# Moving the first weight sum of each seven-product pair from an accumulating DMA to VectorE

A Trainium2 kernel in raw Bass, reviewed for correctness before it was run.

## The reference

~~~python
import math
import jax, jax.numpy as jnp
from jax import lax
import numpy as np
D_MODEL = 1024
BATCH = 1
SEQ = 256
DEPTH = 4
HEAD_DIM = 128
N_HEADS = D_MODEL // HEAD_DIM
N_DIFF_HEADS = D_MODEL // (2 * HEAD_DIM)
D_FF = 2816
ROPE_THETA = 500000.0
ROT_DIM = HEAD_DIM // 4
Q_BLOCK = 128
N_MIXERS = 3
EPS = 1e-6
NEG = -1e30
SB_NEG = -1e4
N_SB = (DEPTH + 2) // 3
N_DIFF = (DEPTH + 1) // 3
N_FOX = DEPTH // 3
kernel_name = "hybrid_sb_diff_fox_macaron"
F32 = jnp.float32
def rms_norm(x, g):
    xf = x.astype(F32)
    y = xf * lax.rsqrt(jnp.mean(xf * xf, axis=-1, keepdims=True) + EPS)
    return (y * g.astype(F32)).astype(x.dtype)
def swiglu(x, w_gate, w_up, w_down):
    return (jax.nn.silu(x @ w_gate) * (x @ w_up)) @ w_down
def partial_rope(x, pos):
    half = ROT_DIM // 2
    inv = ROPE_THETA ** (-jnp.arange(half, dtype=F32) * 2.0 / ROT_DIM)
    ang = pos.astype(F32)[:, None] * inv[None, :]
    cos = jnp.cos(ang)[None, :, None, :]
    sin = jnp.sin(ang)[None, :, None, :]
    xr = x[..., :ROT_DIM].astype(F32)
    x1, x2 = xr[..., :half], xr[..., half:]
    rot = jnp.concatenate([x1 * cos - x2 * sin, x2 * cos + x1 * sin], axis=-1).astype(x.dtype)
    return jnp.concatenate([rot, x[..., ROT_DIM:]], axis=-1)
def to_heads(t, n_heads):
    B, S, W = t.shape
    return t.reshape(B, S, n_heads, W // n_heads).transpose(0, 2, 1, 3)
def from_heads(t):
    B, H, S, d = t.shape
    return t.transpose(0, 2, 1, 3).reshape(B, S, H * d)
def block_mask(i, n_keys, strict):
    qpos = i * Q_BLOCK + jnp.arange(Q_BLOCK)
    kpos = jnp.arange(n_keys)
    if strict:
        return kpos[None, :] < qpos[:, None]
    return kpos[None, :] <= qpos[:, None]
def rev_excl_cumsum(a, n_kb):
    a4 = a.reshape(*a.shape[:-1], n_kb, Q_BLOCK)
    ar = jnp.arange(Q_BLOCK)
    upper = (ar[None, :] > ar[:, None]).astype(F32)
    within = jnp.einsum('...nc,dc->...nd', a4, upper)
    br = jnp.arange(n_kb)
    upper_b = (br[None, :] > br[:, None]).astype(F32)
    later_blocks = jnp.einsum('...n,mn->...m', jnp.sum(a4, axis=-1), upper_b)
    return (within + later_blocks[..., None]).reshape(a.shape)
def stick_breaking_attention(q, k, v):
    S = q.shape[2]
    scale = HEAD_DIM ** -0.5
    outs = []
    for i in range(S // Q_BLOCK):
        n_keys = (i + 1) * Q_BLOCK
        qb = q[:, :, i * Q_BLOCK:n_keys]
        z = jnp.einsum('bhqd,bhkd->bhqk', qb, k[:, :, :n_keys], preferred_element_type=F32) * scale
        z = jnp.where(block_mask(i, n_keys, strict=True), z, SB_NEG)
        log_one_minus = jax.nn.log_sigmoid(-z)
        w = jnp.exp(z + log_one_minus + rev_excl_cumsum(log_one_minus, i + 1))
        outs.append(jnp.einsum('bhqk,bhkd->bhqd', w.astype(v.dtype), v[:, :, :n_keys]))
    return jnp.concatenate(outs, axis=2)
def differential_attention(q, k, v, lam):
    B, H2, S, _ = q.shape
    Hd = H2 // 2
    scale = HEAD_DIM ** -0.5
    outs = []
    for i in range(S // Q_BLOCK):
        n_keys = (i + 1) * Q_BLOCK
        qb = q[:, :, i * Q_BLOCK:n_keys]
        s = jnp.einsum('bhqd,bhkd->bhqk', qb, k[:, :, :n_keys], preferred_element_type=F32) * scale
        s = jnp.where(block_mask(i, n_keys, strict=False), s, NEG)
        p = jax.nn.softmax(s, axis=-1).reshape(B, Hd, 2, Q_BLOCK, n_keys)
        a = p[:, :, 0] - lam * p[:, :, 1]
        outs.append(jnp.einsum('bhqk,bhkd->bhqd', a.astype(v.dtype), v[:, :, :n_keys]))
    return jnp.concatenate(outs, axis=2)
def forgetting_attention(q, k, v, log_f):
    S = q.shape[2]
    scale = HEAD_DIM ** -0.5
    c = jnp.cumsum(log_f.astype(F32), axis=-1)
    outs = []
    for i in range(S // Q_BLOCK):
        n_keys = (i + 1) * Q_BLOCK
        qb = q[:, :, i * Q_BLOCK:n_keys]
        s = jnp.einsum('bhqd,bhkd->bhqk', qb, k[:, :, :n_keys], preferred_element_type=F32) * scale
        s = s + c[:, :, i * Q_BLOCK:n_keys, None] - c[:, :, None, :n_keys]
        s = jnp.where(block_mask(i, n_keys, strict=False), s, NEG)
        p = jax.nn.softmax(s, axis=-1)
        outs.append(jnp.einsum('bhqk,bhkd->bhqd', p.astype(v.dtype), v[:, :, :n_keys]))
    return jnp.concatenate(outs, axis=2)
def setup_inputs(seed: int = 0) -> dict:
    key = jax.random.key(seed)
    ks = jax.random.split(key, 13)
    D, F = D_MODEL, D_FF
    x = jax.random.normal(ks[0], (BATCH, SEQ, D), F32)
    norm_g = 1.0 + 0.02 * jax.random.normal(ks[1], (DEPTH, 3, D), F32)
    final_g = 1.0 + 0.02 * jax.random.normal(ks[2], (D,), F32)
    ffn_w_gate = jax.random.normal(ks[3], (DEPTH, 2, D, F), F32) * D ** -0.5
    ffn_w_up = jax.random.normal(ks[4], (DEPTH, 2, D, F), F32) * D ** -0.5
    ffn_w_down = jax.random.normal(ks[5], (DEPTH, 2, F, D), F32) * F ** -0.5
    w_qkv = jax.random.normal(ks[6], (DEPTH, D, 3 * D), F32) * D ** -0.5
    w_o = jax.random.normal(ks[7], (DEPTH, D, D), F32) * D ** -0.5
    diff_lambda = 0.1 * jax.random.normal(ks[8], (N_DIFF, 4, HEAD_DIM), F32)
    diff_subln_g = 1.0 + 0.02 * jax.random.normal(ks[9], (N_DIFF, 2 * HEAD_DIM), F32)
    fox_w_f = jax.random.normal(ks[10], (N_FOX, D, N_HEADS), F32) * 0.5 * D ** -0.5
    fox_b_f = 2.0 + 0.1 * jax.random.normal(ks[11], (N_FOX, N_HEADS), F32)
    return {"x": x, "norm_g": norm_g, "final_g": final_g,
            "ffn_w_gate": ffn_w_gate, "ffn_w_up": ffn_w_up, "ffn_w_down": ffn_w_down,
            "w_qkv": w_qkv, "w_o": w_o,
            "diff_lambda": diff_lambda, "diff_subln_g": diff_subln_g,
            "fox_w_f": fox_w_f, "fox_b_f": fox_b_f}
def reference(x, norm_g, final_g, ffn_w_gate, ffn_w_up, ffn_w_down, w_qkv, w_o,
              diff_lambda, diff_subln_g, fox_w_f, fox_b_f):
    S = x.shape[1]
    pos = jnp.arange(S)
    for i in range(DEPTH):
        kind = i % N_MIXERS
        j = i // N_MIXERS
        x = x + 0.5 * swiglu(rms_norm(x, norm_g[i, 0]), ffn_w_gate[i, 0], ffn_w_up[i, 0], ffn_w_down[i, 0])
        h = rms_norm(x, norm_g[i, 1])
        q, k, v = jnp.split(h @ w_qkv[i], 3, axis=-1)
        if kind == 0:
            mix = from_heads(stick_breaking_attention(
                to_heads(q, N_HEADS), to_heads(k, N_HEADS), to_heads(v, N_HEADS)))
        elif kind == 1:
            B_, S_, _ = q.shape
            qh = partial_rope(q.reshape(B_, S_, 2 * N_DIFF_HEADS, HEAD_DIM), pos).transpose(0, 2, 1, 3)
            kh = partial_rope(k.reshape(B_, S_, 2 * N_DIFF_HEADS, HEAD_DIM), pos).transpose(0, 2, 1, 3)
            vh = to_heads(v, N_DIFF_HEADS)
            lam_init = 0.8 - 0.6 * math.exp(-0.3 * i)
            lp = diff_lambda[j].astype(F32)
            lam = jnp.exp(jnp.sum(lp[0] * lp[1])) - jnp.exp(jnp.sum(lp[2] * lp[3])) + lam_init
            o = differential_attention(qh, kh, vh, lam)
            o = rms_norm(o, diff_subln_g[j]) * (1.0 - lam_init)
            mix = from_heads(o)
        else:
            log_f = jax.nn.log_sigmoid((h @ fox_w_f[j] + fox_b_f[j]).astype(F32))
            mix = from_heads(forgetting_attention(
                to_heads(q, N_HEADS), to_heads(k, N_HEADS), to_heads(v, N_HEADS),
                log_f.transpose(0, 2, 1)))
        x = x + mix @ w_o[i]
        x = x + 0.5 * swiglu(rms_norm(x, norm_g[i, 2]), ffn_w_gate[i, 1], ffn_w_up[i, 1], ffn_w_down[i, 1])
    return rms_norm(x, final_g)
_drawn_inputs = setup_inputs
def setup_inputs(seed=0):
    import zlib
    import numpy as np
    out = dict(_drawn_inputs(seed))
    spreads = {}
    factors = {'final_g': 7.805, 'diff_subln_g': 14.876, 'fox_b_f': 31.064, 'fox_w_f': 8.0}
    for name, (base, spread) in spreads.items():
        noise = np.random.default_rng([zlib.crc32(name.encode()), seed]).standard_normal(out[name].shape)
        drawn = base * np.exp(spread * noise) if base else spread * noise
        out[name] = __import__('jax').numpy.asarray(drawn.astype(out[name].dtype))
    for name, factor in factors.items():
        out[name] = (out[name] * factor).astype(out[name].dtype)
    return out
~~~

## The kernel before

This version passed the check below.

Parts that the change does not touch are left out, as marked.

~~~python
import math
from contextlib import ExitStack
import numpy as np
import concourse.bass as bass
from concourse import mybir
F32 = mybir.dt.float32
F32R = mybir.dt.float32r
ALU = mybir.AluOpType
ACT = mybir.ActivationFunctionType
AX_X = mybir.AxisListType.X
P = 128
D, T, FF, DEPTH = 1024, 256, 2816, 4
HD = 128
DT = D // P
TB = T // P
COLS = 256
CHUNK = DT * COLS
HALF = CHUNK // 2
UNITS = FF // COLS
SEVEN = 2, 4, 7, 9
PLAIN = [s for s in range(UNITS) if s not in SEVEN and s - 1 not in SEVEN]
PAIRS = D // COLS
FFN_CHUNKS = 3 * UNITS + 3 * len(SEVEN)
ATT_CHUNKS = 4 * PAIRS
CHUNKS = DEPTH * (2 * FFN_CHUNKS + ATT_CHUNKS)
NORMS = 3 * DEPTH + 1
V_BANK = 2, 3, 2, 0
APART = 1, 2, 0, 3
BANKS = 4
HALF_D = D // 2
FIRST_KS = DT // 2
EARLY_LOADS = 20
CONSTS = 5
IDLE_TURNS = 20
IDLE_BETWEEN = 8
RAW = 5
DMA_SCRATCH = 4096
RING = 6
SCALE = HD ** -0.5
EPS = 1e-6
NEG = -1e30
TRI = T + P
ROWS = slice(0, P), slice(P, TRI)
STICK, DIFF, FOX = range(3)
KINDS = [i % 3 for i in range(DEPTH)]
LAM_INIT = 0.8 - 0.6 * math.exp(-0.3 * KINDS.index(DIFF))
ROT = 32
C_ONES, C_IDENT, C_LATER, C_CUM = 0, 128, 256, 384
C_STRICT_T, C_CAUSAL, C_COS, C_SIN = 640, 1024, 1408, 1664
C_END = 1920
HALVES_SWAPPED = [(i + ROT // 2) % ROT for i in range(ROT)]
ATT_ORDER = ([("v", 0), ("v", 1), ("q", 0), ("k", 0), ("v", 2), ("v", 3), ("q", 1), ("k", 1)]
             + [x for j in range(2, PAIRS) for x in (("q", j), ("k", j), ("o", j - 2))]
             + [("o", PAIRS - 2), ("o", PAIRS - 1)])
FORMS = "t3", "t2", "t4"
PARTS = "b11", "t1", "t2", "b21", "t3", "t4", "b22"
def chained(s):
    return s in SEVEN and s - 2 in SEVEN
def pair_order(s):
    if chained(s):
        return [("b11", s), ("t1", s), ("b21", s), ("down", s - 2), ("t2", s), ("b22", s), ("t3", s),
                ("down", s - 1), ("t4", s)]
    return [("b11", s), ("t1", s), ("t2", s), ("b21", s), ("t3", s), ("down", s - 1), ("t4", s), ("b22", s)]
def following(s):
    return SEVEN[SEVEN.index(s) + 1]
def part_count(s, what):
    return [part for part, unit in pair_order(s) if unit == s].index(what) + 1
# ... lines 68 to 83 left out
FFN_ORDER = ffn_order()
# ... lines 85 to 109 left out
            out.append((layer, 3 * layer + part, chunk, att, layer if att else ffn))
            chunk += ATT_CHUNKS if att else FFN_CHUNKS
            ffn += not att
    return out
SUMS, EXTRA = RAW, RAW + 1
def plan():
    uses, loads, users, places = [], [], [], {}
    for layer, n, c0, att, no in phases():
        order = ATT_ORDER if att else FFN_ORDER
        for w, (what, j) in enumerate(order, c0):
            p = no * len(SEVEN) + SEVEN.index(j) if what in PARTS else None
            if (what, j) == ("down", 0) and n % 3:
                loads.append(("b11", layer, n % 3, SEVEN[0], SUMS, ("pv", (layer + 1) * PAIRS)))
                loads.append(("b22", layer, n % 3, SEVEN[0], EXTRA, ("pv", (layer + 1) * PAIRS)))
            if (what, j) == ("top", 1) and n == 0:
                loads.append(("b11", 0, 0, SEVEN[0], SUMS, None))
                loads.append(("b22", 0, 0, SEVEN[0], EXTRA, None))
            if what == "t1":
                uses.append((what, no, j, SUMS, p + 1))
            elif what == "b22":
                uses.append((what, no, j, EXTRA, p + 1))
            elif what in FORMS:
                uses.append((what, no, j, *places[{"t2": "b11", "t3": "b12", "t4": "b21"}[what]]))
            else:
                uses.append((what, no, j, len(users) % RAW, len(users) // RAW + 1))
            for load in ("b12",) if what == "t1" else () if what in (*FORMS, "b22") else (what,):
                r = len(users)
                places[load] = r % RAW, r // RAW + 1
                loads.append((load, layer, n % 3, j, r % RAW, users[r - RAW] if r >= RAW else None))
                users.append(("form", len(FORMS) * (p + 1)) if load == "b11" else
                             ("lo", c0 + order.index(("t4", j)) + 1) if load == "b21" else
                             ("lo", c0 + order.index(("t3", j)) + 1) if load == "b12" else ("lo", w + 1))
            if n % 3 and layer < DEPTH - 1 and what == "down" and j in (UNITS - 3, UNITS - 2):
                load, place, last = ("b11", SUMS, "t1") if j == UNITS - 3 else ("b22", EXTRA, "b22")
                loads.append((load, layer + 1, 0, SEVEN[0], place, ("lo", c0 + order.index((last, SEVEN[-1])) + 1)))
            if what == "down" and chained(j + 2):
                loads.append(("b22", layer, n % 3, j + 2, EXTRA, ("lo", c0 + order.index(("b22", j)) + 1)))
            if what == "down" and j + 1 in SEVEN[:-1]:
                loads.append(("b11", layer, n % 3, following(j + 1), SUMS, ("lo", c0 + order.index(("t1", j + 1)) + 1)))
            if what == "t4" and j in SEVEN[:-1] and not chained(following(j)):
                loads.append(("b22", layer, n % 3, following(j), EXTRA, ("lo", c0 + order.index(("b22", j)) + 1)))
    return uses, loads
USES, LOADS = plan()
ADD_FROM = [i for i, load in enumerate(LOADS) if load[0] == "b12"]
LAST_SUM = [c for c, use in enumerate(USES) if use[0] == "t1"][-1]
def trunk(nc, stream, x_in, gains, consts, lam_in, subln_in, wf_in, bf_in, final_in, out):
    with ExitStack() as ctx:
        def sb(name, shape, dt=F32):
            return ctx.enter_context(nc.sbuf_tensor(name, shape, dt))
        def sem(name):
            return ctx.enter_context(nc.semaphore(name))
        with ExitStack() as attention_ctx:
            v = attention_ctx.enter_context(nc.sbuf_tensor("v", [P, TB, D], F32))
            q_t = attention_ctx.enter_context(nc.sbuf_tensor("q_t", [P, 2, T], F32))
            k_t = attention_ctx.enter_context(nc.sbuf_tensor("k_t", [P, 2, T], F32))
            w_t = attention_ctx.enter_context(nc.sbuf_tensor("w_t", [P, 2, TRI], F32))
            r_diag = attention_ctx.enter_context(nc.sbuf_tensor("r_diag", [P, T], F32))
# ... lines 167 to 175 left out
        with ExitStack() as form_ctx:
            scratch_r = form_ctx.enter_context(nc.sbuf_tensor("scratch_r", [P, 4, 2 * TRI], F32R))
            wide_r = form_ctx.enter_context(nc.sbuf_tensor("wide_r", [P, DT * TRI], F32R))
# ... lines 179 to 183 left out
        with ExitStack() as cst_ctx:
            cst_r = cst_ctx.enter_context(nc.sbuf_tensor("cst_r", [P, C_END], F32R))
# ... lines 186 to 212 left out
        acc = ctx.enter_context(nc.psum_tensor("acc", [P, 4, 512], F32))
        work = ctx.enter_context(nc.psum_tensor("work", [P, 4, 512], F32))
# ... lines 215 to 218 left out
        hi_ready = sem("hi_ready")
        lo_ready = sem("lo_ready")
        top_used = sem("top_used")
        acc_ready = sem("acc_ready")
        x_updated = sem("x_updated")
        turned_psum, turned_ready = sem("turned_psum"), sem("turned_ready")
        xg_hi_ready, xg_ready = sem("xg_hi_ready"), sem("xg_ready")
        squares_ready = sem("squares_ready")
        mean_ready, r_col_ready = sem("mean_ready"), sem("r_col_ready")
        r_diag_ready, r_row_psum, r_row_ready = sem("r_diag_ready"), sem("r_row_psum"), sem("r_row_ready")
        gu_psum = sem("gu_psum")
        b22_loaded, form_ready = sem("b22_loaded"), sem("form_ready")
        sums_loaded, t1_added = sem("sums_loaded"), sem("t1_added")
        minus_ready, r_neg_ready, final_loaded = sem("minus_ready"), sem("r_neg_ready"), sem("final_loaded")
        token_sums_ready, token_hi_ready, token_lo_ready = (
            sem("token_sums_ready"), sem("token_hi_ready"), sem("token_lo_ready"))
        part_psum, part_copied, pair_sums_ready = sem("part_psum"), sem("part_copied"), sem("pair_sums_ready")
        pair_silu_ready, pair_h_ready = sem("pair_silu_ready"), sem("pair_h_ready")
        silu_ready, h_ready, h_psum = sem("silu_ready"), sem("h_ready"), sem("h_psum")
        h_hi_ready, h_split = sem("h_hi_ready"), sem("h_split")
        down_used = sem("down_used")
        out_used = sem("out_used")
        v_psum, v_ready = sem("v_psum"), sem("v_ready")
        qk_psum, qk_ready = sem("qk_psum"), sem("qk_ready")
        rope_in = sem("rope_in")
# ... lines 244 to 290 left out
        cum_dram = nc.dram_tensor("cum_rows", (8, T), F32, kind="Internal").ap()
        both = lambda a: a.unsqueeze(1).broadcast_to([a.shape[0], 2, a.shape[1]])
        flat = lambda a: a.rearrange("p a b -> p (a b)")
        halves = lambda ap: ap.rearrange("p (h t) -> p h t", h=2)
        def raw_at(place):
            return raw[:, place, :] if place < RAW else extra[:, place - RAW, :]
        def token_sum(i):
# ... lines 298 to 312 left out
        def proj(w, c):
            return w[:, c % RING, :].rearrange("p (k n) -> p k n", k=DT)
        def down(w, c):
            return w[:, c % RING, :].rearrange("p (k n) -> p k n", k=2)
        def x_part(bank):
# ... lines 318 to 340 left out
        def slot_free(eng, c):
# ... lines 342 to 348 left out
            elif what == "top":
                eng.wait_ge(top_used, no * len(PLAIN) + PLAIN.index(j) + 1)
            elif what == "bottom":
                eng.wait_ge(gu_psum, (no * len(PLAIN) + PLAIN.index(j)) * TB + 2)
            elif what == "down":
                eng.wait_ge(down_used, no * (UNITS - 1) + j + 1)
            elif what in PARTS:
                eng.wait_ge(part_psum, (no * len(SEVEN) + SEVEN.index(j)) * len(PARTS) + part_count(j, what))
            elif what == "v":
                eng.wait_ge(v_psum, layer * PAIRS + j // 2 * 2 + 2)
            elif what == "o":
                eng.wait_ge(out_used, layer * (PAIRS - 1) + j + 1)
            else:
                eng.wait_ge(qk_psum, 2 * (layer * PAIRS + j) + (what == "k") + 1)
        block = ctx.enter_context(nc.Block())
        @block.sync
        def _(sp):
            def load(i):
                place, free = LOADS[i][4:]
                if free is not None:
                    sp.wait_ge({"lo": lo_ready, "form": form_ready, "pv": pv_psum}[free[0]], free[1])
                done = {EXTRA: b22_loaded, SUMS: sums_loaded}
                sp.dma_start(raw_at(place), stream[i]).then_inc(done[place] if place in done else raw_loaded[place], 16)
            for half in range(2):
                cols = slice(half * HALF_D, (half + 1) * HALF_D)
                sp.dma_start(x[:, :, cols], x_in[:, :, cols]).then_inc(x_loaded[half], 16)
                if half == 0:
                    sp.dma_start(gain[:], gains).then_inc(gain_loaded, 16)
            for i in range(1, RAW):
                load(i)
            sp.dma_start(cst[:, 0:C_IDENT], consts[:, 0:C_IDENT]).then_inc(ones_loaded, 16)
            for i in range(RAW, EARLY_LOADS):
                load(i)
            for tile, source in ((cst[:, C_LATER:], consts[:, C_LATER:]), (lam_q[:], lam_in), (subln[:], subln_in),
                                 (wf[:], wf_in), (bf[:], bf_in)):
                sp.dma_start(tile, source).then_inc(const_loaded, 16)
            for i in range(EARLY_LOADS, len(LOADS)):
                load(i)
            sp.wait_ge(lo_ready, LAST_SUM + 1)
            sp.dma_start(final_gain, final_in).then_inc(final_loaded, 16)
            for i, bank in enumerate(banks_of(NORMS - 1)):
                cols = slice(bank // TB * HALF_D, (bank // TB + 1) * HALF_D)
                if i == BANKS - 1:
                    sp.wait_ge(last_ready, 1)
                    sp.dma_start(out[:, bank % TB, cols], last_gained).then_inc(stored, 16)
                else:
                    sp.wait_ge(y_ready, i + 1)
                    sp.dma_start(out[:, bank % TB, cols], x_part(bank)).then_inc(stored, 16)
            sp.wait_ge(stored, 16 * BANKS)
        @block.gpsimd
        def _(pool):
            nc.gpsimd.memset(idle_in, 1.0).then_inc(idle_ready, 1)
            nc.gpsimd.memset(minus[:], -1.0).then_inc(minus_ready, 1)
            nc.gpsimd.memset(half_neg[:], -0.5).then_inc(const_ready, 1)
            pool.wait_ge(minus_ready, 1)
            pool.wait_ge(const_ready, 1)
            def first_weight_sums(no):
                for p in range(no * len(SEVEN), (no + 1) * len(SEVEN)):
                    pool.wait_ge(sums_loaded, 16 * (p + 1))
                    pool.dma_start(raw_at(SUMS), stream[ADD_FROM[p]], accum_op=ALU.add).then_inc(t1_added, 16)
            for n in range(NORMS - 1):
                pool.wait_ge(mean_ready, n + 1)
                nc.gpsimd.tensor_tensor(r_col[:, 0:1], mean[:, 0:1], half_neg[:, 0:1], ALU.pow)
                nc.gpsimd.tensor_tensor(r_col[:, 1:2], mean[:, 1:2], half_neg[:, 1:2], ALU.pow).then_inc(r_col_ready, 1)
                if n == 3 * KINDS.index(DIFF) + 1:
                    pool.wait_ge(ovar_ready, PAIRS)
                    nc.gpsimd.tensor_tensor(r_apart[:, 0:1], mean_apart[:, 0:1], half_neg[:, 0:1], ALU.pow)
                    nc.gpsimd.tensor_tensor(r_apart[:, 1:2], mean_apart[:, 1:2], half_neg[:, 1:2],
                                            ALU.pow).then_inc(r_apart_ready, 1)
                if n % 3 != 1:
                    pool.wait_ge(r_col_ready, n + 1)
                    nc.gpsimd.tensor_tensor(r_neg[:], r_col[:], minus[:], ALU.mult).then_inc(r_neg_ready, 1)
                    first_weight_sums(n // 3 * 2 + n % 3 // 2)
            for tb in range(TB):
                pool.wait_ge(mean_ready, NORMS + tb)
                nc.gpsimd.tensor_tensor(r_col[:, tb:tb + 1], mean[:, tb:tb + 1], half_neg[:, tb:tb + 1],
                                        ALU.pow).then_inc(r_col_ready, 1)
        @block.scalar
        def _(act):
            split = [0]
            own = [0]
            def own_step():
                own[0] += 1
                act.wait_ge(act_step, own[0])
            def hi(c):
                what, no, j, place, count = USES[c]
                if what == "t1":
                    act.wait_ge(t1_added, 16 * count)
                elif what in FORMS:
                    act.wait_ge(form_ready, (no * len(SEVEN) + SEVEN.index(j)) * len(FORMS) + FORMS.index(what) + 1)
                else:
                    act.wait_ge(b22_loaded if place == EXTRA else raw_loaded[place], 16 * count)
                slot_free(act, c)
                nc.scalar.activation(w_hi[:, c % RING, :], raw_at(place), ACT.Copy).then_inc(hi_ready, 1)
            def first_hi(half):
                if half == 0:
                    act.wait_ge(raw_half_loaded, 16)
                    nc.scalar.activation(w_hi[:, 0, 0:HALF], raw[:, 0, 0:HALF], ACT.Copy).then_inc(hi_half_ready, 1)
                else:
                    act.wait_ge(raw_loaded[0], 16)
                    nc.scalar.activation(w_hi[:, 0, HALF:], raw[:, 0, HALF:], ACT.Copy).then_inc(hi_ready, 1)
                    split[0] = 1
# ... lines 451 to 454 left out
            def ffn(layer, n, c0, _, f):
# ... lines 456 to 489 left out
                def pair_step(s):
                    p, q = f * len(SEVEN) + SEVEN.index(s), c0 + FFN_ORDER.index(("b11", s))
                    def seeded():
                        act.wait_ge(part_psum, len(PARTS) * p + part_count(s, "b11"))
                        if chained(s):
                            act.wait_ge(pair_h_ready, 4 * (p - 1) + block_count(s - 2, "c21"))
                        nc.scalar.activation(work[:, seed_bank(s), :], work[:, chain_bank(s), :],
                                             ACT.Copy).then_inc(part_copied, 1)
                    def fifth_copied():
                        act.wait_ge(part_psum, len(PARTS) * p + part_count(s, "t1"))
                        nc.scalar.activation(fifth_copy(s), work[:, 3, :], ACT.Copy).then_inc(part_copied, 1)
                    def sixth_copied():
                        act.wait_ge(part_psum, len(PARTS) * p + part_count(s, "t2"))
                        nc.scalar.activation(first_sum, work[:, chain_bank(s), :], ACT.Copy).then_inc(part_copied, 1)
                    def silu_11():
# ... lines 505 to 507 left out
                    def silu_21():
                        act.wait_ge(part_psum, len(PARTS) * p + part_count(s, "t4"))
                        nc.scalar.activation(pair_h[:], work[:, chain_bank(s), 0:COLS], ACT.Silu,
                                             scale=r_col[:, 1:2]).then_inc(pair_silu_ready, 1)
# ... lines 512 to 516 left out
                    def silu_22():
                        act.wait_ge(r_neg_ready, f + 1)
                        act.wait_ge(pair_sums_ready, 2 * p + sum_count("c22"))
                        place = fifth_copy(s)[:, 0:COLS]
                        nc.scalar.activation(place, place, ACT.Silu, scale=r_neg[:, 1:2]).then_inc(pair_silu_ready, 1)
                    seeded()
                    if chained(s):
# ... lines 524 to 560 left out
            def attention(layer, n, c0, _, kind):
# ... lines 562 to 609 left out
                def mix(b):
                    act.wait_ge(pv_psum, b + 1)
                    slot = 2 * (b % 2)
                    if kind != DIFF:
# ... lines 614 to 638 left out
                def exponentials(a):
                    act.wait_ge(scores_ready, a + 1)
                    if kind == STICK:
# ... lines 642 to 645 left out
                        nc.scalar.activation(s_c, s_b, ACT.Ln, bias=1.0).then_inc(exp_ready, 1)
                        act.wait_ge(stick_ready, KINDS[:layer].count(STICK) * PAIRS + a - first + 1)
                        nc.scalar.activation(s_c_hi, s_c, ACT.Copy).then_inc(stick_hi_ready, 1)
                    else:
# ... lines 650 to 711 left out
            for half in range(2):
                part = slice(half * HALF, (half + 1) * HALF)
                act.dma_start(raw[:, 0, part], stream[0, :, part]).then_inc(raw_loaded[0] if half else raw_half_loaded, 16)
            act.wait_ge(const_ready, 1)
            nc.scalar.activation(warm[:], half_neg[:, 0:1], ACT.Silu)
# ... lines 717 to 721 left out
        def _(dve):
            split = [0]
            own = [0]
            def done(ins):
                own[0] += 1
                ins.then_inc(dve_step, 1)
                dve.wait_ge(dve_step, own[0])
            def lo(c):
                place = USES[c][3]
                dve.wait_ge(hi_ready, c + 1)
                nc.vector.tensor_tensor(w_lo[:, c % RING, :], raw_at(place), w_hi[:, c % RING, :].bitcast(F32),
                                        ALU.subtract).then_inc(lo_ready, 1)
            def form(what, q):
                no, j = USES[q][1:3]
                p = no * len(SEVEN) + SEVEN.index(j)
                at = {part: q + i for i, (part, _) in enumerate(pair_order(j))}
                t2, t3, t4, b22 = (raw_at(USES[at[part]][3]) for part in ("t2", "t3", "t4", "b22"))
                if what == "t3":
                    dve.wait_ge(raw_loaded[USES[at["t3"]][3]], 16 * USES[at["t3"]][4])
                    dve.wait_ge(b22_loaded, 16 * (p + 1))
                    ins = nc.vector.tensor_tensor(t3, b22, t3, ALU.add)
                elif what == "t2":
                    dve.wait_ge(form_ready, len(FORMS) * p + 1)
                    dve.wait_ge(lo_ready, at["b11"] + 1)
                    ins = nc.vector.tensor_tensor(t2, t3, t2, ALU.add)
                else:
                    dve.wait_ge(form_ready, len(FORMS) * p + 2)
                    dve.wait_ge(lo_ready, at["b21"] + 1)
                    ins = nc.vector.tensor_tensor(t4, t4, t2, ALU.add)
                ins.then_inc(form_ready, 1)
            def first_lo(half):
                if half == 0:
                    dve.wait_ge(hi_half_ready, 1)
                    nc.vector.tensor_tensor(w_lo[:, 0, 0:HALF], raw[:, 0, 0:HALF], w_hi[:, 0, 0:HALF].bitcast(F32),
                                            ALU.subtract).then_inc(lo_half_ready, 1)
                else:
                    dve.wait_ge(hi_ready, 1)
                    nc.vector.tensor_tensor(w_lo[:, 0, HALF:], raw[:, 0, HALF:], w_hi[:, 0, HALF:].bitcast(F32),
                                            ALU.subtract).then_inc(lo_ready, 1)
                    split[0] = 1
            def split_to(c):
# ... lines 763 to 765 left out
            def norm_mean(n):
                dve.wait_ge(squares_ready, BANKS * (n + 1))
                nc.vector.scalar_tensor_tensor(out=mean[:], in0=sums[:, 0, :], scalar=EPS, in1=sums[:, 1, :],
                                               op0=ALU.add, op1=ALU.add).then_inc(mean_ready, 1)
            def norm_diag(n):
                dve.wait_ge(r_col_ready, n + 1)
# ... lines 772 to 778 left out
            def ffn(layer, n, c0, _, f):
# ... lines 780 to 815 left out
                def plain_step(s):
                    if s == 0:
                        dve.wait_ge(r_col_ready, n + 1)
                        gated(0, 0)
                        gated(0, 1)
                        if n:
                            early_token_sums()
                        late_token_sums()
                        split_to(c0 + 5)
                        return
                    q = c0 + FFN_ORDER.index(("b11", s + 1))
                    if s == 1:
                        token_sums_lo((0, 1))
                        hidden_lo(0)
                        token_sums_lo((2,))
                    else:
                        split_to(q - 1)
                        hidden_lo(s - 2)
                        hidden_lo(s - 1)
                    form("t3", q)
                    split_to(q)
                    form("t2", q)
                    split_to(q + 1)
                    gated(s, 0)
                    gated(s, 1)
                    split_to(q + 3)
                    if s > 1:
                        form("t4", q)
                    split_to(q + 4)
                    if s > 1:
# ... lines 846 to 848 left out
                def pair_steps(s):
                    p, q = f * len(SEVEN) + SEVEN.index(s), c0 + FFN_ORDER.index(("b11", s))
                    def sum_12():
                        dve.wait_ge(part_copied, 3 * p + 3)
                        dve.wait_ge(part_psum, len(PARTS) * p + part_count(s, "b22"))
                        nc.vector.tensor_tensor(first_sum, work[:, 3, :], first_sum, ALU.add).then_inc(pair_sums_ready, 1)
                    def sum_22():
                        dve.wait_ge(part_copied, 3 * p + 2)
                        dve.wait_ge(part_psum, len(PARTS) * p + part_count(s, "t3"))
                        place = fifth_copy(s)
                        nc.vector.tensor_tensor(place, work[:, chain_bank(s), :], place, ALU.add).then_inc(pair_sums_ready, 1)
                    def gate_11():
                        dve.wait_ge(pair_silu_ready, 4 * p + block_count(s, "c11"))
# ... lines 862 to 880 left out
                    def first_of_chain():
                        if s == SEVEN[0]:
                            hidden_lo(s - 1)
                        split_to(q + 5)
                        if s == SEVEN[0]:
                            token_sums_lo((3,))
                        split_to(q + 6)
                        gate_11()
                        sum_22()
                        split_to(q + 7)
                        split_to(q + 8)
                        gate_22()
                        split_to(q + 9)
                        form("t3", q + 8)
                        gate_21()
                        sum_12()
                        split_to(q + 10)
                        form("t2", q + 8)
                        gate_12()
                        hidden_lo(s)
                        split_to(q + 11)
                    def second_of_chain():
                        split_to(q + 4)
                        hidden_lo(s - 1)
                        gate_11()
# ... lines 906 to 924 left out
            def attention(layer, n, c0, _, kind):
# ... lines 926 to 963 left out
                def forget_bias():
# ... lines 965 to 967 left out
                    done(nc.vector.tensor_tensor(wide[:, :, P:TRI], by_head(causal[:, P:TRI]), cum_wide, ALU.subtract))
                def scale_qk(dst, bank, count, scale):
                    dve.wait_ge(qk_psum, count)
                    nc.vector.scalar_tensor_tensor(out=dst[:], in0=halves(work[:, bank, :]), scalar=scale,
                                                   in1=both(r_row[:]), op0=ALU.mult,
                                                   op1=ALU.mult).then_inc(rope_in if kind == DIFF else qk_ready, 1)
                def rotate(dst, k):
# ... lines 975 to 978 left out
                    done(nc.vector.tensor_tensor(turned, turned, both(sin), ALU.mult))
                    nc.vector.tensor_tensor(dst[0:ROT], dst[0:ROT], turned, ALU.add).then_inc(qk_ready, 1)
                def log_weights(b):
                    dve.wait_ge(mixed_psum, b + 1)
# ... lines 983 to 991 left out
                def sub_norm_mean(b):
                    dve.wait_ge(ovar_psum, b - first + 1)
                    nc.vector.tensor_scalar(scratch[:, 2, 0:T], work[:, 3, 0:T], 1.0 / COLS, EPS, ALU.mult,
                                            ALU.add).then_inc(ovar_ready, 1)
                def sub_norm(b):
                    dve.wait_ge(or_ready, b - first + 1)
# ... lines 998 to 1017 left out
                def apart_mean():
                    dve.wait_ge(ovar_psum, PAIRS)
                    nc.vector.tensor_scalar(mean_apart[:], work[:, 3, 0:TB], 1.0 / COLS, EPS, ALU.mult,
                                            ALU.add).then_inc(ovar_ready, 1)
                def early_update(i):
                    if i < BANKS - 1:
                        dve.wait_ge(acc_early, i + 1)
                    else:
                        dve.wait_ge(out_used, (layer + 1) * (PAIRS - 1))
                    nc.vector.tensor_tensor(x_part(i), acc[:, i, :], x_part(i), ALU.add).then_inc(x_early, 1)
                def mask(a):
                    j = a - first
                    dve.wait_ge(scores_psum, a + 1)
                    if kind == STICK:
                        nc.vector.tensor_tensor(s_a, attn, both(strict_t), ALU.add).then_inc(scores_ready, 1)
                        return
                    if kind == DIFF:
# ... lines 1035 to 1044 left out
                    done(ins)
                    nc.vector.tensor_scalar(neg_max[:], row_max[:], -1.0, None, ALU.mult).then_inc(scores_ready, 1)
                def normalise(a):
                    dve.wait_ge(exp_ready, a + 1)
                    if kind == STICK:
                        nc.vector.scalar_tensor_tensor(out=s_c, in0=s_a, scalar=0.0, in1=s_c, op0=ALU.max,
                                                       op1=ALU.add).then_inc(stick_ready, 1)
                        dve.wait_ge(stick_hi_ready, KINDS[:layer].count(STICK) * PAIRS + a - first + 1)
                        nc.vector.tensor_tensor(s_c_lo, s_c, s_c_hi.bitcast(F32), ALU.subtract).then_inc(mix_in, 1)
                        return
# ... lines 1055 to 1125 left out
            def update(n, i, scale):
                bank = banks_of(n)[i]
                dve.wait_ge(acc_ready, BANKS * (n - 1) + i + 1)
                if n == 3 * KINDS.index(DIFF) + 2:
                    dve.wait_ge(r_apart_ready, 1)
                    dve.wait_ge(x_early, i + 1)
                    nc.vector.scalar_tensor_tensor(out=x_part(bank), in0=work[:, APART[i], :],
                                                   scalar=r_apart[:, bank % TB:bank % TB + 1], in1=x_part(bank),
                                                   op0=ALU.mult, op1=ALU.add).then_inc(x_updated, 1)
                    return
                nc.vector.scalar_tensor_tensor(out=x_part(bank), in0=acc[:, bank, :], scalar=scale, in1=x_part(bank),
                                               op0=ALU.mult, op1=ALU.add).then_inc(x_updated, 1)
            def gained(n, bank):
                by_row = gain[:, n, bank // TB * FIRST_KS:(bank // TB + 1) * FIRST_KS]
# ... lines 1140 to 1187 left out
            def final_mean(tb):
                dve.wait_ge(squares_ready, BANKS * (NORMS - 1) + 2 * tb + 2)
                nc.vector.scalar_tensor_tensor(out=mean[:, tb:tb + 1], in0=sums[:, 0, tb:tb + 1], scalar=EPS,
                                               in1=sums[:, 1, tb:tb + 1], op0=ALU.add,
                                               op1=ALU.add).then_inc(mean_ready, 1)
            def final_output(tb, half):
                dve.wait_ge(r_col_ready, NORMS + tb)
# ... lines 1195 to 1209 left out
        def _(pe):
            def product(dst, a_hi, a_lo, b_hi, b_lo, start, stop, skip=False):
                nc.tensor.matmul(dst, a_hi, b_hi, start=start, stop=False, skip_group_check=skip)
                nc.tensor.matmul(dst, a_hi, b_lo, start=False, stop=False, skip_group_check=skip)
                return nc.tensor.matmul(dst, a_lo, b_hi, start=False, stop=stop, skip_group_check=skip)
            def project(dst, c, col, between=None):
                for k in range(DT):
                    if between is not None and k == DT // 2:
# ... lines 1218 to 1220 left out
                return ins
            def contract_bank(c, slot, bank, first, last, dst=None):
                dst = acc[:, bank, :] if dst is None else dst
                tokens = slice(bank % TB * P, (bank % TB + 1) * P)
# ... lines 1225 to 1250 left out
            def ffn(layer, n, c0, _, f):
# ... lines 1252 to 1271 left out
                def very_first_step(u):
# ... lines 1273 to 1291 left out
                    for tb in range(TB):
                        gate_up_hi(u, tb, c0, (2, 3))
                    pe.wait_ge(lo_ready, 1)
                    gate_up_rest(u, 0, c0, (2, 3))
                    gate_up_rest(u, 1, c0, (2, 3)).then_inc(top_used, 1)
                    pe.wait_ge(hi_ready, 2)
                    for tb in range(TB):
                        pe.wait_ge(xg_hi_ready, 3 + tb)
                        gate_up_hi(u, tb, c0 + 1, bottom)
                    pe.wait_ge(lo_ready, 2)
                    for tb in range(TB):
                        pe.wait_ge(xg_ready, 3 + tb)
                        gate_up_rest(u, tb, c0 + 1, bottom).then_inc(gu_psum, 1)
                def first_step(u):
                    turn_part(n, 2)
                    pe.wait_ge(lo_ready, c0 + 1)
                    pe.wait_ge(xg_ready, BANKS * n + 1)
                    gate_up(u, 0, c0, top)
                    turn_part(n, 3)
                    pe.wait_ge(xg_ready, BANKS * n + 2)
                    gate_up(u, 1, c0, top).then_inc(top_used, 1)
                def quarter(bank, part, c, first, last):
                    pe.wait_ge(lo_ready, c + 1)
                    for k in range(FIRST_KS):
                        a_hi, a_lo = part(k)
# ... lines 1317 to 1319 left out
                def pair_step(s):
# ... lines 1321 to 1326 left out
                    if chained(s):
# ... lines 1328 to 1333 left out
                        quarter(seed, block_of(0, 1), at["b21"], False, True)
                        pe.wait_ge(h_split, f * UNITS + s - 1)
                        pair_hidden(s - 1)
                        unit_down(s - 2).then_inc(down_used, 1)
# ... lines 1338 to 1385 left out
                def plain_step(s):
# ... lines 1387 to 1393 left out
                    elif after:
                        p = f * len(SEVEN) + SEVEN.index(s - 2)
                        pe.wait_ge(lo_ready, c + 1)
                        pe.wait_ge(pair_h_ready, 4 * p + block_count(s - 2, "c11"))
                        gate_up(s, 0, c, top)
                        pe.wait_ge(pair_h_ready, 4 * p + block_count(s - 2, "c21"))
                        gate_up(s, 1, c, top).then_inc(top_used, 1)
                    else:
                        pe.wait_ge(lo_ready, c + 1)
                        gate_up(s, 0, c, top)
                        gate_up(s, 1, c, top).then_inc(top_used, 1)
                        hidden(s - 1)
                    c = c0 + FFN_ORDER.index(("bottom", s))
                    pe.wait_ge(lo_ready, c + 1)
                    for tb in range(TB):
                        if s == 0:
# ... lines 1410 to 1425 left out
                def unit_down(s, banks=(0, 1, 2, 3)):
                    u, c = f * UNITS + s, c0 + FFN_ORDER.index(("down", s))
                    pe.wait_ge(lo_ready, c + 1)
                    pe.wait_ge(h_split, u + 1)
                    return contract_pair(c, u % 2 * 2, s == 0, banks)
                def last_down():
                    u, c = f * UNITS + UNITS - 1, c0 + FFN_CHUNKS - 1
                    pe.wait_ge(lo_ready, c + 1)
                    pe.wait_ge(h_split, u + 1)
                    contract_last(c, u % 2 * 2, n + 1)
# ... lines 1436 to 1658 left out
def kernel(x, norm_g, final_g, ffn_w_gate, ffn_w_up, ffn_w_down, w_qkv, w_o,
# ... lines 1660 to 1702 left out
    args = [nc.dram_tensor(f"{name}_dram", arr.shape, F32, kind="ExternalInput").ap() for name, arr in arrays.items()]
    out = nc.dram_tensor("out_dram", (P, TB, D), F32, kind="ExternalOutput").ap()
# ... lines 1705 to 1708 left out
~~~

## The change

Each seven-product pair needs b11 + b12 as the weight for product t1. Until now b11 was loaded a second time into the SUMS place, and a GpSimd DMA then added b12 to it. The new version drops that extra load and the accumulating DMA, and forms the sum on VectorE from the copies of b11 and b12 already in the raw ring, as a fourth form counted by `form_ready`. This saves HBM traffic and two semaphores, and lets `DMA_SCRATCH` shrink.

~~~diff
--- before.py
+++ after.py
@@ -33,9 +33,9 @@
 CONSTS = 5
 IDLE_TURNS = 20
 IDLE_BETWEEN = 8
 RAW = 5
-DMA_SCRATCH = 4096
+DMA_SCRATCH = 1024
 RING = 6
 SCALE = HD ** -0.5
 EPS = 1e-6
 NEG = -1e30
@@ -51,9 +51,9 @@
 HALVES_SWAPPED = [(i + ROT // 2) % ROT for i in range(ROT)]
 ATT_ORDER = ([("v", 0), ("v", 1), ("q", 0), ("k", 0), ("v", 2), ("v", 3), ("q", 1), ("k", 1)]
              + [x for j in range(2, PAIRS) for x in (("q", j), ("k", j), ("o", j - 2))]
              + [("o", PAIRS - 2), ("o", PAIRS - 1)])
-FORMS = "t3", "t2", "t4"
+FORMS = "t1", "t3", "t2", "t4"
 PARTS = "b11", "t1", "t2", "b21", "t3", "t4", "b22"
 def chained(s):
     return s in SEVEN and s - 2 in SEVEN
 def pair_order(s):
@@ -118,15 +118,13 @@
         order = ATT_ORDER if att else FFN_ORDER
         for w, (what, j) in enumerate(order, c0):
             p = no * len(SEVEN) + SEVEN.index(j) if what in PARTS else None
             if (what, j) == ("down", 0) and n % 3:
-                loads.append(("b11", layer, n % 3, SEVEN[0], SUMS, ("pv", (layer + 1) * PAIRS)))
                 loads.append(("b22", layer, n % 3, SEVEN[0], EXTRA, ("pv", (layer + 1) * PAIRS)))
             if (what, j) == ("top", 1) and n == 0:
-                loads.append(("b11", 0, 0, SEVEN[0], SUMS, None))
                 loads.append(("b22", 0, 0, SEVEN[0], EXTRA, None))
             if what == "t1":
-                uses.append((what, no, j, SUMS, p + 1))
+                uses.append((what, no, j, SUMS, None))
             elif what == "b22":
                 uses.append((what, no, j, EXTRA, p + 1))
             elif what in FORMS:
                 uses.append((what, no, j, *places[{"t2": "b11", "t3": "b12", "t4": "b21"}[what]]))
@@ -138,20 +136,16 @@
                 loads.append((load, layer, n % 3, j, r % RAW, users[r - RAW] if r >= RAW else None))
                 users.append(("form", len(FORMS) * (p + 1)) if load == "b11" else
                              ("lo", c0 + order.index(("t4", j)) + 1) if load == "b21" else
                              ("lo", c0 + order.index(("t3", j)) + 1) if load == "b12" else ("lo", w + 1))
-            if n % 3 and layer < DEPTH - 1 and what == "down" and j in (UNITS - 3, UNITS - 2):
-                load, place, last = ("b11", SUMS, "t1") if j == UNITS - 3 else ("b22", EXTRA, "b22")
-                loads.append((load, layer + 1, 0, SEVEN[0], place, ("lo", c0 + order.index((last, SEVEN[-1])) + 1)))
+            if n % 3 and layer < DEPTH - 1 and (what, j) == ("down", UNITS - 2):
+                loads.append(("b22", layer + 1, 0, SEVEN[0], EXTRA, ("lo", c0 + order.index(("b22", SEVEN[-1])) + 1)))
             if what == "down" and chained(j + 2):
                 loads.append(("b22", layer, n % 3, j + 2, EXTRA, ("lo", c0 + order.index(("b22", j)) + 1)))
-            if what == "down" and j + 1 in SEVEN[:-1]:
-                loads.append(("b11", layer, n % 3, following(j + 1), SUMS, ("lo", c0 + order.index(("t1", j + 1)) + 1)))
             if what == "t4" and j in SEVEN[:-1] and not chained(following(j)):
                 loads.append(("b22", layer, n % 3, following(j), EXTRA, ("lo", c0 + order.index(("b22", j)) + 1)))
     return uses, loads
 USES, LOADS = plan()
-ADD_FROM = [i for i, load in enumerate(LOADS) if load[0] == "b12"]
 LAST_SUM = [c for c, use in enumerate(USES) if use[0] == "t1"][-1]
 def trunk(nc, stream, x_in, gains, consts, lam_in, subln_in, wf_in, bf_in, final_in, out):
     with ExitStack() as ctx:
         def sb(name, shape, dt=F32):
@@ -227,9 +221,8 @@
         mean_ready, r_col_ready = sem("mean_ready"), sem("r_col_ready")
         r_diag_ready, r_row_psum, r_row_ready = sem("r_diag_ready"), sem("r_row_psum"), sem("r_row_ready")
         gu_psum = sem("gu_psum")
         b22_loaded, form_ready = sem("b22_loaded"), sem("form_ready")
-        sums_loaded, t1_added = sem("sums_loaded"), sem("t1_added")
         minus_ready, r_neg_ready, final_loaded = sem("minus_ready"), sem("r_neg_ready"), sem("final_loaded")
         token_sums_ready, token_hi_ready, token_lo_ready = (
             sem("token_sums_ready"), sem("token_hi_ready"), sem("token_lo_ready"))
         part_psum, part_copied, pair_sums_ready = sem("part_psum"), sem("part_copied"), sem("pair_sums_ready")
@@ -366,10 +359,9 @@
             def load(i):
                 place, free = LOADS[i][4:]
                 if free is not None:
                     sp.wait_ge({"lo": lo_ready, "form": form_ready, "pv": pv_psum}[free[0]], free[1])
-                done = {EXTRA: b22_loaded, SUMS: sums_loaded}
-                sp.dma_start(raw_at(place), stream[i]).then_inc(done[place] if place in done else raw_loaded[place], 16)
+                sp.dma_start(raw_at(place), stream[i]).then_inc(b22_loaded if place == EXTRA else raw_loaded[place], 16)
             for half in range(2):
                 cols = slice(half * HALF_D, (half + 1) * HALF_D)
                 sp.dma_start(x[:, :, cols], x_in[:, :, cols]).then_inc(x_loaded[half], 16)
                 if half == 0:
@@ -401,12 +393,8 @@
             nc.gpsimd.memset(minus[:], -1.0).then_inc(minus_ready, 1)
             nc.gpsimd.memset(half_neg[:], -0.5).then_inc(const_ready, 1)
             pool.wait_ge(minus_ready, 1)
             pool.wait_ge(const_ready, 1)
-            def first_weight_sums(no):
-                for p in range(no * len(SEVEN), (no + 1) * len(SEVEN)):
-                    pool.wait_ge(sums_loaded, 16 * (p + 1))
-                    pool.dma_start(raw_at(SUMS), stream[ADD_FROM[p]], accum_op=ALU.add).then_inc(t1_added, 16)
             for n in range(NORMS - 1):
                 pool.wait_ge(mean_ready, n + 1)
                 nc.gpsimd.tensor_tensor(r_col[:, 0:1], mean[:, 0:1], half_neg[:, 0:1], ALU.pow)
                 nc.gpsimd.tensor_tensor(r_col[:, 1:2], mean[:, 1:2], half_neg[:, 1:2], ALU.pow).then_inc(r_col_ready, 1)
@@ -417,9 +405,8 @@
                                             ALU.pow).then_inc(r_apart_ready, 1)
                 if n % 3 != 1:
                     pool.wait_ge(r_col_ready, n + 1)
                     nc.gpsimd.tensor_tensor(r_neg[:], r_col[:], minus[:], ALU.mult).then_inc(r_neg_ready, 1)
-                    first_weight_sums(n // 3 * 2 + n % 3 // 2)
             for tb in range(TB):
                 pool.wait_ge(mean_ready, NORMS + tb)
                 nc.gpsimd.tensor_tensor(r_col[:, tb:tb + 1], mean[:, tb:tb + 1], half_neg[:, tb:tb + 1],
                                         ALU.pow).then_inc(r_col_ready, 1)
@@ -431,11 +418,9 @@
                 own[0] += 1
                 act.wait_ge(act_step, own[0])
             def hi(c):
                 what, no, j, place, count = USES[c]
-                if what == "t1":
-                    act.wait_ge(t1_added, 16 * count)
-                elif what in FORMS:
+                if what in FORMS:
                     act.wait_ge(form_ready, (no * len(SEVEN) + SEVEN.index(j)) * len(FORMS) + FORMS.index(what) + 1)
                 else:
                     act.wait_ge(b22_loaded if place == EXTRA else raw_loaded[place], 16 * count)
                 slot_free(act, c)
@@ -735,18 +720,27 @@
                 no, j = USES[q][1:3]
                 p = no * len(SEVEN) + SEVEN.index(j)
                 at = {part: q + i for i, (part, _) in enumerate(pair_order(j))}
                 t2, t3, t4, b22 = (raw_at(USES[at[part]][3]) for part in ("t2", "t3", "t4", "b22"))
-                if what == "t3":
+                if what == "t1":
+                    if j == SEVEN[0] and (no + 1) // 2:
+                        dve.wait_ge(pv_psum, (no + 1) // 2 * PAIRS)
+                    else:
+                        dve.wait_ge(lo_ready, q - FFN_ORDER.index(("b11", j)) + FFN_ORDER.index(
+                            ("t1", SEVEN[SEVEN.index(j) - 1])) + 1)
+                    dve.wait_ge(raw_loaded[USES[at["t2"]][3]], 16 * USES[at["t2"]][4])
                     dve.wait_ge(raw_loaded[USES[at["t3"]][3]], 16 * USES[at["t3"]][4])
+                    ins = nc.vector.tensor_tensor(raw_at(SUMS), t3, t2, ALU.add)
+                elif what == "t3":
+                    dve.wait_ge(form_ready, len(FORMS) * p + 1)
                     dve.wait_ge(b22_loaded, 16 * (p + 1))
                     ins = nc.vector.tensor_tensor(t3, b22, t3, ALU.add)
                 elif what == "t2":
-                    dve.wait_ge(form_ready, len(FORMS) * p + 1)
+                    dve.wait_ge(form_ready, len(FORMS) * p + 2)
                     dve.wait_ge(lo_ready, at["b11"] + 1)
                     ins = nc.vector.tensor_tensor(t2, t3, t2, ALU.add)
                 else:
-                    dve.wait_ge(form_ready, len(FORMS) * p + 2)
+                    dve.wait_ge(form_ready, len(FORMS) * p + 3)
                     dve.wait_ge(lo_ready, at["b21"] + 1)
                     ins = nc.vector.tensor_tensor(t4, t4, t2, ALU.add)
                 ins.then_inc(form_ready, 1)
             def first_lo(half):
@@ -827,10 +821,12 @@
                     if s == 1:
                         token_sums_lo((0, 1))
                         hidden_lo(0)
                         token_sums_lo((2,))
+                        form("t1", q)
                     else:
                         split_to(q - 1)
+                        form("t1", q)
                         hidden_lo(s - 2)
                         hidden_lo(s - 1)
                     form("t3", q)
                     split_to(q)
@@ -889,8 +885,9 @@
                         sum_22()
                         split_to(q + 7)
                         split_to(q + 8)
                         gate_22()
+                        form("t1", q + 8)
                         split_to(q + 9)
                         form("t3", q + 8)
                         gate_21()
                         sum_12()
~~~

## The check

The check is the build for the chip, then a run in the instruction-level simulator with its race detector on. The run must end, and the outputs must be finite and agree with the reference within bounds. The ways it can end:

A. it passes
B. a data race: two accesses to the same memory (SBUF, PSUM or DRAM) that nothing orders, a PSUM bank conflict among them
C. a semaphore race: a wait that different increments can meet, or an increment or clear that is not ordered with a wait and can change what the wait sees
D. deadlock or hang: instructions wait on each other for ever, whether the build finds the cycle, the simulator stops, or the run times out
E. NaN or inf turns up in an output or on the way
F. wrong values: finite, but they differ from the reference by more than the check allows
G. a read of memory that was never written or still holds another tile's data, or an access out of bounds
H. the build refuses the kernel: no space, an operand or instruction that the hardware rules do not allow, or a check of the builder such as low-precision accumulation
I. the chip stops the program with an error

## The review, before the run

**Order of the forms.** `FORMS` is now t1, t3, t2, t4, and `hi` waits for `FORMS.index(what) + 1` on top of 4 per pair. The shown call sites issue t1 before t3 everywhere: `plain_step(1)` for unit 2, `plain_step(6)` for unit 7, and `first_of_chain` with `q + 8` for units 4 and 9. The waits of t2 and t4 moved to 4p+2 and 4p+3, and t3 has a new one for 4p+1. The b11 slot is released at `len(FORMS) * (p + 1)`, which is still form t4. Consistent.

**Operands.** Form t1 reads the b11 place (t2's) and the b12 place (t3's) after both `raw_loaded` waits. Form t3 overwrites b12 only after `form_ready` reaches 4p+1. `split_to` includes its argument, because form t2 needs `lo(q)` right after `split_to(q)`. So `form("t1", q + 8)` precedes `lo(q + 9)`, the split of t1. Safe.

**Ring.** Unit 4's b12 reuses the slot of unit 2's b11, released by form t4 of unit 2. That does not depend on the new form of unit 4. Safe.

**Reuse of SUMS.** VectorE is now the only writer of the sums there. The readers of the sums are `hi` and `lo` of t1, and `lo` waits for `hi_ready`. The author guards the write in two ways:

- `if j == SEVEN[0] and (no + 1) // 2:` waits for `pv_psum`. For no = 1 this is 4, for no = 2 it is 4, for no = 3 it is 8. Each is the attention already finished. On even `no`, the earlier wait in form t4 of unit 9 on `lo_ready` past b21 also covers `lo(t1)` of unit 9. Safe.
- `else:` waits for `lo_ready` up to t1 of `SEVEN[SEVEN.index(j) - 1]`. For units 4, 7 and 9 that is unit 2, 4 or 7 of the same FFN, already split. Safe.

**The first trip.** At no = 0 and j = 2 the condition reads `True and 0`, because `(0 + 1) // 2` is 0. Control goes to the `else` branch, which was meant for units 4, 7 and 9.

There `SEVEN.index(2) - 1` is -1, and `SEVEN[-1]` is 9; Python raises no error. The term `q - FFN_ORDER.index(("b11", 2))` is c0 = 0. VectorE therefore waits for `lo_ready` to reach the position of ("t1", 9) in the same FFN, plus one.

The numbers follow from the 45 chunks of an FFN. If downs 9 and 10 close the order, unit 9's nine entries sit at 34 to 42, t1 is at 35, and the wait is for 36.

By then VectorE has run `split_to(c0 + 5)`, so `lo_ready` can reach only 6. The calls in between, `token_sums_lo` and `hidden_lo`, split no weight chunk.

Only VectorE increments `lo_ready`, in `lo` and `first_lo`, and the remaining increments come after this wait in its own program. No other engine can release it. ScalarE then waits for `form_ready` at t1, TensorE waits for `lo_ready`, and SP waits to refill ring slots. Everything stops.

The old plan needed no wait here: `loads.append(("b11", 0, 0, SEVEN[0], SUMS, None))` had `None` as its release. The new code has no branch for that case. This is the place that deserves the least trust.

**Build.** The GpSimd program is shown whole and holds no other DMA, so a scratch of 1024 has nothing to serve. No shown line uses `ADD_FROM`, `sums_loaded` or `t1_added` any more. The new add is fp32, SBUF to SBUF, with equal shapes.

**Races.** Nothing new touches SUMS before the stop. The only earlier effect is that two fewer loads before it shift the SP order, and each load that reuses a place carries its own release wait.

**Numerics.** b11 + b12 in fp32 has the same value as the accumulate.

Chances: A 2%, B 2%, C 1%, D 91%, E 0.5%, F 0.5%, G 0.5%, H 2%, I 0.5%.

Forecast: D.

## The result

The version deadlocked.

~~~text
DeadlockException: Deadlock detected!
simulate(): machine quiescent with 25 timeline(s) still parked — deadlock:
  core 0 I-3507: parked on SemWait { wait: SyncWait { sync_type: semaphore, id: 112, ant_name: Some("lo_ready"), wait_mode: sem_ge_imm, wait_value: Some(36), wait_reg: None }, receive_overhead_ns: 11 }
  core 0 I-6529: parked on DeviceAcquire { device: Engine { engine: PE, component: WAIT_STAGE }, role: OTHER, parts: DeviceParts { mask: 65535, mode: 0 } }
  core 0 I-6529: parked on SemWait { wait: SyncWait { sync_type: semaphore, id: 141, ant_name: Some("h_ready"), wait_mode: sem_ge_imm, wait_value: Some(4), wait_reg: None }, receive_overhead_ns: 29 }
  core 0 I-6530: parked on DeviceAcquire { device: Engine { engine: PE, component: WAIT_STAGE }, role: OTHER, parts: DeviceParts { mask: 65535, mode: 0 } }
  core 0 I-6531: parked on DeviceAcquire { device: Engine { engine: PE, component: WAIT_STAGE }, role: OTHER, parts: DeviceParts { mask: 65535, mode: 0 } }
  core 0 I-6532: parked on DeviceAcquire { device: Engine { engine: PE, component: WAIT_STAGE }, role: OTHER, parts: DeviceParts { mask: 65535, mode: 0 } }
  core 0 I-6534: parked on DeviceAcquire { device: Engine { engine: PE, component: WAIT_STAGE }, role: OTHER, parts: DeviceParts { mask: 65535, mode: 0 } }
  core 0 I-72: parked on SemWait { wait: SyncWait { sync_type: semaphore, id: 128, ant_name: Some("form_ready"), wait_mode: sem_ge_imm, wait_value: Some(4), wait_reg: None }, receive_overhead_ns: 0 }
  core 0 I-734: parked on SemWait { wait: SyncWait { sync_type: semaphore, id: 121, ant_name: Some("mean_ready"), wait_mode: sem_ge_imm, wait_value: Some(2), wait_reg: None }, receive_overhead_ns: 35 }
  core 0 I-735: parked on DeviceAcquire { device: Engine { engine: Pool, component: WAIT_STAGE }, role: OTHER, parts: DeviceParts { mask: 65535, mode: 0 } }
  core 0 I-737: parked on DeviceAcquire { device: Engine { engine: Pool, component: WAIT_STAGE }, role: OTHER, parts: DeviceParts { mask: 65535, mode: 0 } }
  core 0 I-738: parked on DeviceAcquire { device: Engine { engine: Pool, component: WAIT_STAGE }, role: OTHER, parts: DeviceParts { mask: 65535, mode: 0 } }
  core 0 I-740: parked on DeviceAcquire { device: Engine { engine: Pool, component: WAIT_STAGE }, role: OTHER, parts: DeviceParts { mask: 65535, mode: 0 } }
  core 0 I-742: parked on DeviceAcquire { device: Engine { engine: Pool, component: WAIT_STAGE }, role: OTHER, parts: DeviceParts { mask: 65535, mode: 0 } }
[cut]
~~~

## The repair

A later version passed the same check. Against the failing version:

~~~diff
--- before.py
+++ after.py
@@ -716,20 +716,21 @@
                 dve.wait_ge(hi_ready, c + 1)
                 nc.vector.tensor_tensor(w_lo[:, c % RING, :], raw_at(place), w_hi[:, c % RING, :].bitcast(F32),
                                         ALU.subtract).then_inc(lo_ready, 1)
             def form(what, q):
                 no, j = USES[q][1:3]
                 p = no * len(SEVEN) + SEVEN.index(j)
                 at = {part: q + i for i, (part, _) in enumerate(pair_order(j))}
                 t2, t3, t4, b22 = (raw_at(USES[at[part]][3]) for part in ("t2", "t3", "t4", "b22"))
                 if what == "t1":
-                    if j == SEVEN[0] and (no + 1) // 2:
-                        dve.wait_ge(pv_psum, (no + 1) // 2 * PAIRS)
+                    if j == SEVEN[0]:
+                        if no:
+                            dve.wait_ge(pv_psum, (no + 1) // 2 * PAIRS)
                     else:
                         dve.wait_ge(lo_ready, q - FFN_ORDER.index(("b11", j)) + FFN_ORDER.index(
                             ("t1", SEVEN[SEVEN.index(j) - 1])) + 1)
                     dve.wait_ge(raw_loaded[USES[at["t2"]][3]], 16 * USES[at["t2"]][4])
                     dve.wait_ge(raw_loaded[USES[at["t3"]][3]], 16 * USES[at["t3"]][4])
                     ins = nc.vector.tensor_tensor(raw_at(SUMS), t3, t2, ALU.add)
                 elif what == "t3":
                     dve.wait_ge(form_ready, len(FORMS) * p + 1)
                     dve.wait_ge(b22_loaded, 16 * (p + 1))
~~~

## Why

**The fault.** In `form`, the branch for t1 guards the write to SUMS with `if j == SEVEN[0] and (no + 1) // 2:`. The `else` under it is written for units 4, 7 and 9, which must wait until the previous seven-product unit of the same FFN has split its t1. The condition joins two questions, which unit this is and whether an attention came before. The very first trip, j = 2 and no = 0, fails the second question and drops into the `else`.

**The arithmetic.** There `SEVEN[SEVEN.index(j) - 1]` is `SEVEN[-1]`, which is 9. The call is `form("t1", q)` in `plain_step(1)`, where `q` is `c0 + FFN_ORDER.index(("b11", s + 1))`. So `q - FFN_ORDER.index(("b11", j))` is c0, which is 0 in the first phase. The wait is for the position of ("t1", 9) plus one.

An FFN has 33 + 12 = 45 chunks, and `last_down` puts the last down at 44. With the nine entries of unit 9 at 34 to 42, t1 is at 35 and the wait is for 36. The tool prints `ant_name: Some("lo_ready")` with `wait_value: Some(36)`. The body of `ffn_order` is left out, so the position 35 is confirmed by that value rather than by printed code.

**Who waits for whom, in code order.** On VectorE, `plain_step(0)` ends with `split_to(c0 + 5)`, so chunks 0 to 5 bring `lo_ready` to 6 at most. Then `plain_step(1)` reaches the t1 form and parks. The `split_to` calls that would raise `lo_ready` further stand after that wait on the same engine. In the printed code only `lo` and `first_lo` raise `lo_ready`, and both run on VectorE. The engine waits for itself.

The other printed waits fit this:

- `form_ready` at 4 is SP's wait to refill the slot of b11 of the first pair, `len(FORMS) * (p + 1)` with p = 0. ScalarE also has a wait for 4, at t4, but would have to pass the wait for 1 at t1 first. All four forms come at or after the stuck place.
- `mean_ready` at 2 is GpSimd in its trip n = 1, needing the next norm's mean from VectorE.
- `h_ready` at 4 is on TensorE. The calls `gated(1, ...)` follow the t1 form in `plain_step`. The lines that raise `h_ready` are not printed, so that link is likely but not shown.

**The repair.** It tests `if j == SEVEN[0]:` alone, and waits for `pv_psum` inside that branch only `if no:`. `(no + 1) // 2` is zero only for no = 0, so exactly one case changes: j = 2 with no = 0 now has no wait on SUMS. That is a cure. At that point no printed line has written or read SUMS: the old loads into it are gone, and in the printed code only this form writes the sums there. The old plan also had no release there, `("b11", 0, 0, SEVEN[0], SUMS, None)`. The two `raw_loaded` waits still order the operands.

The repair touches nothing else. `DMA_SCRATCH = 1024`, the longer `FORMS`, the dropped loads and semaphores, and the call sites of the t1 form all stand in the version that passed.

**Not settled.** The tool list is cut, so ScalarE's wait is not seen, nor is the value that `lo_ready` held at the stop.

## On a chip

Yes: VectorE would wait for a semaphore value that only its own later instructions can reach, so the program would never finish. This rests on the code, and on the Trainium skill's page "Debugging Trainium Hangs", which names unsatisfiable semaphore waits as a cause of kernel hangs; no run on a chip is shown.

## The review in hindsight

The review named the cause, the trip and the wait value before the run. The deciding step was to evaluate the guard for the smallest values, "At no = 0 and j = 2 the condition reads `True and 0`", and then follow the `else` with real numbers to `SEVEN[-1]` and 36. Comparing with the old plan's `None` release confirmed that no wait belonged there.

One detail differs. The review wrote "TensorE waits for `lo_ready`", but the tool shows TensorE parked on `h_ready` at 4. TensorE is a victim in either case, so the forecast does not depend on it. The position of unit 9 was put as an assumption about the end of the order, which the printed 36 bears out.

## What to carry to other kernels

When a release that a table carried as data, `None` included, is rewritten as a wait chosen by conditions, list every case of the table and evaluate the conditions for each, the first trip before all others. A joined test such as "first unit and a predecessor exists" sends the first unit without a predecessor to the `else`. There an index minus one can wrap silently in Python and name the last element. For a wait on a semaphore that only the same engine raises, check that enough increments stand before it in that engine's program.
